# Three-block transformer forward pass with attention variants and PEER experts

A Trainium2 kernel in Tile, and a series of changes to it. Each change is traced through the code, then its result is given.

`Stream` loads weight tiles into four `raw` slots and cuts each into F32R high and low parts, and `mm3` forms a projection from three matmuls per contraction block. Between projections `Background.tick` advances generators such as `chunk`, which resumes `rope`, and `head`; a bare `yield` ends a generator's turn for that tick, so each of these makes one step per tick. PSUM is divided by tag into four `acc`, two `h` and two `m` banks; ScalarE and VectorE empty them, and the attention values of layers 0 and 1 are kept in `jd`. Data dependencies between engines are tracked through the tiles, a slot is reused only after the last reader of its earlier tile, and `body` runs under `tc.manual_schedule()`, which keeps the order in which the code issues work.

## The inputs

The reference program's inputs, by name, type and shape:

~~~text
x: float32 [1, 256, 1024]
ln_g: float32 [2, 2, 1024]
ln_b: float32 [2, 2, 1024]
w_qkv_a: float32 [1, 1024, 3072]
w_o_a: float32 [1, 1024, 1024]
lambda_qk_a: float32 [1, 4, 64]
subln_g_a: float32 [1, 128]
w_kv_b: float32 [1024, 2048]
w_q_b: float32 [1, 1024, 1024]
w_o_b: float32 [1, 1024, 1024]
peer_w_q: float32 [2, 1024, 1024]
peer_sub_keys: float32 [2, 8, 2, 128, 64]
peer_u: float32 [2, 16384, 1024]
peer_v: float32 [2, 16384, 1024]
attn_pre_norm_2: float32 [1, 1024]
attn_post_norm_2: float32 [1, 1024]
w_in_2: float32 [1, 1024, 7168]
conv_w_2: float32 [1, 4, 1024]
conv_b_2: float32 [1, 1024]
w_rg_a_2: float32 [1, 4, 256, 256]
b_rg_a_2: float32 [1, 1024]
w_rg_i_2: float32 [1, 4, 256, 256]
b_rg_i_2: float32 [1, 1024]
lru_lambda_2: float32 [1, 1024]
w_branch_attn_2: float32 [1, 1024, 1024]
w_branch_lru_2: float32 [1, 1024, 1024]
w_out_2: float32 [1, 1024, 1024]
mlp_pre_norm_2: float32 [1, 1024]
mlp_post_norm_2: float32 [1, 1024]
w_mlp_up_2: float32 [1, 1024, 4096]
w_mlp_down_2: float32 [1, 4096, 1024]
~~~

## The kernel

This version passes the check below. Parts that the changes do not touch are left out, as marked.

~~~python
import math
from contextlib import ExitStack
import numpy as np
import concourse.bass as bass
import concourse.tile as tile
from concourse import mybir
F32 = mybir.dt.float32
F32R = mybir.dt.float32r
F16 = mybir.dt.float16
U16 = mybir.dt.uint16
I32 = mybir.dt.int32
AF = mybir.ActivationFunctionType
ALU = mybir.AluOpType
AX = mybir.AxisListType
P = 128
D = 1024
T = 256
NB = 2
KD = D // P
ALPHA = (2.0 * 2) ** 0.25
NEG = -1e30
LOWEST = -3.4028234663852886e38
GSCALE = 2.0 ** 14
NJ = 4
PARTS = 3
DEFER = 6
ROUTE_US = 1.25
GROUP_US = 1.65
GSPLIT = 112
class Stream:
    def __init__(self, nc, raw, parts, srcs, ahead, split_ahead):
        self.nc, self.raw, self.parts, self.srcs = nc, raw, parts, srcs
        self.ahead, self.split_ahead = ahead, split_ahead
        self.loaded, self.cut, self.used = [], [], 0
        self.own, self.extra = {}, 0
    def load(self, upto):
        while len(self.loaded) < min(upto, len(self.srcs)):
            i = len(self.loaded)
            t = self.raw.tile([P, 1024], F32, tag="raw", name=f"raw{i}")
            self.nc.sync.dma_start(t, self.srcs[i])
            self.loaded.append(t)
    def split(self, upto, oldest):
        while len(self.cut) < min(upto, len(self.srcs)):
# ... lines 44 to 52 left out
            hi = pool.tile([P, 1024], F32R, tag="hi" + n, name=f"hi{i}")
            lo = pool.tile([P, 1024], F32R, tag="lo" + n, name=f"lo{i}")
# ... lines 55 to 58 left out
    def next(self):
        i = self.used
        self.used += 1
        self.load(i + 1 + self.ahead)
        self.split(i + 1 + self.split_ahead + self.extra, i)
        got = self.cut[i]
        self.cut[i] = None
        return got
    def keep(self, first, count, pool):
        for i in range(self.used + first, self.used + first + count):
            assert i >= len(self.cut)
            self.own[i] = pool
class Background:
    def __init__(self):
        self.live, self.owed, self.taken, self.budget = [], {}, 0, 0.0
    def add(self, gen):
        self.live.append(gen)
    def two_banks(self):
        while self.taken == 2:
            yield
        self.taken += 1
    def tick(self):
        self.taken, budget = 0, self.budget
        for g in list(self.live):
            spent = self.owed.pop(g, 0.0)
            while spent < budget or budget == 0.0:
                try:
                    cost = next(g)
                except StopIteration:
                    self.live.remove(g)
                    break
                if cost is None or budget == 0.0:
                    spent = budget
                    break
                spent += cost
            if g in self.live:
                self.owed[g] = spent - budget
    def drain(self):
        while self.live:
            self.tick()
class Kernel:
    def __init__(self, tc, ctx, a):
# ... lines 101 to 103 left out
        self.const = ctx.enter_context(tc.tile_pool(name="const", bufs=1))
        self.psp = ctx.enter_context(tc.tile_pool(name="psp", bufs=1, space=bass.MemoryType.PSUM))
        self.dram = ctx.enter_context(tc.tile_pool(name="dram", bufs=1, space=bass.MemoryType.DRAM))
        raw = ctx.enter_context(tc.tile_pool(name="raw", bufs=4))
        parts = ctx.enter_context(tc.tile_pool(name="parts", bufs=PARTS))
# ... lines 109 to 111 left out
        self.xh = c.tile([P, KD, T], F32R, tag="xh", name="xh")
        self.xl = c.tile([P, KD, T], F32R, tag="xl", name="xl")
        self.passed = []
        self.jd = c.tile([P, NB, D], F32, tag="jd", name="jd")
        self.eps = {}
        for eps in (1e-5, 1e-6):
            self.eps[eps] = c.tile([P, 1], F32, tag=f"eps{eps}", name=f"eps{eps}")
            self.nc.gpsimd.memset(self.eps[eps], eps)
        self.ident = c.tile([P, P], F32, tag="ident", name="ident")
        self.nc.sync.dma_start(self.ident, a["c_ident"])
    def ps(self, tag):
        self.n += 1
        return self.psp.tile([P, 512], F32, tag=tag, name=f"ps_{tag}{self.n}", bufs={"acc": 4, "h": 2, "m": 2}[tag])
    def mm3(self, out, lh, ll, rh, rl, start, stop):
        mm = self.nc.tensor.matmul
        mm(out, lh, rh, start=start, stop=False)
        mm(out, lh, rl, start=False, stop=False)
        mm(out, ll, rh, start=False, stop=stop)
    def part(self, hi, lo, src):
        self.nc.scalar.copy(hi, src)
        self.nc.vector.tensor_sub(lo, src, hi)
    def proj_t(self, xh, xl, banks="h"):
        hi, lo = self.st.next()
        hi = hi.rearrange("p (k n) -> p k n", k=KD)
        lo = lo.rearrange("p (k n) -> p k n", k=KD)
        o = self.ps(banks)[:, :T]
        for k in range(KD):
            rh, rl = (x[k // 2][:, k % 2] if isinstance(x, tuple) else x[:, k] for x in (xh, xl))
            self.mm3(o, hi[:, k], lo[:, k], rh, rl, k == 0, k == KD - 1)
        return o
    def mm_n(self, acc, xh, xl, hi, lo, start, stop):
        mm = self.nc.tensor.matmul
        for x, w, a, b in ((xh, hi, start, False), (xh, lo, False, False), (xl, hi, False, stop)):
            for half in range(2):
                mm(acc[half], x, w[:, half * 512 : half * 512 + 512], start=a, stop=b)
    def proj_n(self, xh, xl, count, pool, defer, ready=None):
        self.st.keep(count - defer, defer, pool)
        acc, held = None, []
# ... lines 150 to 167 left out
        return acc
    def proj_half(self, xh, xl, dst, banks="h"):
        acc = [self.ps(banks) for _ in range(NB)]
        mm = self.nc.tensor.matmul
# ... lines 172 to 184 left out
    def junction(self, first):
        ctx = ExitStack()
        jp = ctx.enter_context(self.tc.tile_pool(name=f"j{self.n}", bufs=1, side="right", reuse_waits="tile"))
        self.n += 1
        self.st.keep(first, NJ, jp)
        return ctx
# ... lines 191 to 206 left out
    def rsqrt(self, pool, out, v, eps, scale=1.0):
        nc = self.nc
        x, y, z = (pool.tile([P, 1], F32, tag=f"rs_{c}", name=f"rs{c}{self.n}", bufs=2) for c in "xyz")
        self.n += 1
        nc.scalar.activation(y, v, AF.Ln, scale=scale, bias=self.eps[eps])
        nc.scalar.activation(y, y, AF.Exp, scale=-0.5)
        nc.vector.tensor_scalar(x, v, scale, eps, ALU.mult, ALU.add)
        yield
        nc.vector.scalar_tensor_tensor(z, y, y, x, ALU.mult, ALU.mult)
        nc.vector.tensor_scalar(z, z, -0.5, 1.5, ALU.mult, ALU.add)
        nc.vector.tensor_tensor(out, y, z, ALU.mult)
        yield
    def bcast(self, pool, src, tag):
        t = pool.tile([P, D], F32, tag=tag, name=f"{tag}{self.n}")
        self.n += 1
        self.nc.sync.dma_start(t, src.unsqueeze(0).to_broadcast([P, D]))
        return t
    def gains(self, pool, tag, *srcs, late=None):
        t = pool.tile([P, len(srcs), D], F32, tag=tag, name=f"gains{self.n}")
        self.n += 1
        for i, src in enumerate(srcs):
            load = lambda i=i, src=src: self.nc.sync.dma_start(t[:, i], src.unsqueeze(0).to_broadcast([P, D]))
            if late is None:
                load()
            else:
                late.append(load)
        return [t[:, i] for i in range(len(srcs))]
    def transposed(self, b, h, src, dst=None):
        ps = self.ps("m")
        for j in range(4):
            k = h * 4 + j
            self.nc.tensor.transpose(ps[:, j * P : j * P + P], src[:, k * P : k * P + P], self.ident)
        v = ps.rearrange("p (k t) -> p k t", k=4)
        sl = (slice(None), slice(h * 4, h * 4 + 4), slice(b * P, b * P + P))
        xh, xl = dst or (self.xh, self.xl)
        self.part(xh[sl], xl[sl], v)
    def norm(self, pool, b, acc, x, g, beta):
        nc = self.nc
        y = pool.tile([P, D], F32, tag="ln_y", name=f"lny{self.n}", bufs=2)
        st = pool.tile([P, 2, 6], F32, tag="ln_s", name=f"lns{self.n}", bufs=2)
        mv = pool.tile([P, 2], F32, tag="ln_m", name=f"lnm{self.n}", bufs=2)
        r = pool.tile([P, 1], F32, tag="ln_r", name=f"lnr{self.n}", bufs=2)
# ... lines 249 to 264 left out
    def layer_norm(self, pool, acc, x, g, beta, after=None):
# ... lines 266 to 274 left out
        self.half_pass(0, tiles)
        u1 = after(1) if after else x[:, 1]
        for h in range(2):
            self.transposed(1, h, u1)
# ... lines 279 to 301 left out
    def plan_peer(self, layer):
        a = self.a
        return [x[layer, i] for x, n in ((a["peer_w_q"], 8), (a["peer_u"], P), (a["peer_v"], P)) for i in range(n)]
    def layer0(self, pool_x):
        nc, tc, a = self.nc, self.tc, self.a
        with ExitStack() as ctx:
            one = ctx.enter_context(tc.tile_pool(name="l0", bufs=1))
            tctx = ctx.enter_context(ExitStack())
            two = tctx.enter_context(tc.tile_pool(name="l0b", bufs=2))
            nc.scalar.preload_act_table_set("natural_log_exp_and_others")
            xt = one.tile([P, KD, T], F32, tag="xt", name="xt0")
# ... lines 313 to 316 left out
            for i in range(4):
                sl = (slice(None), slice(2 * i, 2 * i + 2))
                self.part(self.xh[sl], self.xl[sl], xt[sl])
                if i < 2:
                    self.st.split(i + 1, 0)
            cos = one.tile([P, T], F32, tag="cos", name="cos0")
            sin = one.tile([P, T], F32, tag="sin", name="sin0")
            nc.sync.dma_start(cos, a["c_cos"])
            nc.sync.dma_start(sin, a["c_sin"])
            ones = one.tile([P, P], F32, tag="ones", name="ones0")
            nc.gpsimd.memset(ones, 1.0 / P)
            lp = one.tile([P, 4, 64], F32, tag="lp", name="lp0")
            nc.sync.dma_start(lp.rearrange("p a b -> p (a b)"), a["lam"].unsqueeze(0).to_broadcast([P, 256]))
            gcol = one.tile([P, 1], F32, tag="gcol", name="gcol0")
            nc.sync.dma_start(gcol, a["subln"])
            nc.vector.tensor_scalar(gcol, gcol, 0.8, None, ALU.mult)
            lprod = one.tile([P, 2, 64], F32, tag="lprod", name="lprod0")
            ls = one.tile([P, 2], F32, tag="ls", name="ls0")
            lam = one.tile([P, 1], F32, tag="lamc", name="lam0")
            nc.vector.tensor_tensor(lprod, lp[:, 0:4:2], lp[:, 1:4:2], ALU.mult)
            nc.vector.tensor_reduce(ls, lprod, AX.X, ALU.add)
            nc.scalar.activation(ls, ls, AF.Exp)
            nc.vector.tensor_tensor(lam, ls[:, 0:1], ls[:, 1:2], ALU.subtract)
            nc.vector.tensor_scalar(lam, lam, 0.8 - 0.6 * math.exp(0.0), None, ALU.add)
            x = pool_x.tile([P, NB, D], F32, tag="x", name="x0")
            oh = one.tile([P, KD, T], F32R, tag="oh", name="oh0")
            ol = one.tile([P, KD, T], F32R, tag="ol", name="ol0")
            v = self.jd
            halves, past, done = set(), set(), set()
            def rope(o, n):
                z = two.tile([P, T], F32, tag="z", name=f"z{n}")
                sw = two.tile([P, T], F32, tag="sw", name=f"sw{n}", bufs=4)
                mc = two.tile([P, T], F32, tag="mc", name=f"mc{n}", bufs=4)
                r = two.tile([P, T], F32, tag="rr", name=f"rr{n}", bufs=4)
                nc.scalar.copy(z, o)
                nc.vector.tensor_tensor(mc, o, cos, ALU.mult)
                for q in range(4):
                    to, src = slice(32 * q, 32 * q + 32), slice(32 * (q ^ 1), 32 * (q ^ 1) + 32)
                    nc.gpsimd.tensor_tensor(sw[to], z[src], sin[src], ALU.mult)
                yield
                nc.vector.tensor_tensor(r, mc, sw, ALU.add)
                yield r
            def scores(q, k):
                s = [self.ps("acc") for _ in range(2)]
                for qb in range(NB):
                    for m in range(2):
                        rows = slice(64 * m, 64 * m + 64)
                        nc.tensor.matmul(
                            s[m][:, P * qb : P * qb + P * (qb + 1)],
                            q[rows, qb * P : qb * P + P],
                            k[rows, : P * (qb + 1)],
                            start=True,
                            stop=True,
                            tile_position=(64 * m, 0),
                        )
                return s
            def head(h, s):
                blocks = (slice(0, P), slice(P, 3 * P))
                p = two.tile([P, 2, 3 * P], F32, tag="p", name=f"p{h}", bufs=3)
                aa = two.tile([P, 3, P], F32, tag="aa", name=f"aa{h}", bufs=3)
                mx = two.tile([P, 2, 2], F32, tag="mx", name=f"mx{h}", bufs=4)
                sm = two.tile([P, 2, 2], F32, tag="sm", name=f"sm{h}", bufs=4)
                for m in range(2):
                    late = s[m][:64, 64:448].rearrange("p (a b) -> p a b", b=64)[:, 0:5:4]
                    nc.vector.memset(late, NEG)
                    for qb in range(NB):
                        nc.vector.tensor_reduce(mx[:, qb, m : m + 1], s[m][:, blocks[qb]], AX.X, ALU.max)
                nc.vector.tensor_scalar(mx, mx, -0.125, None, ALU.mult)
                yield
                for m in range(2):
                    for qb in range(NB):
                        nc.scalar.activation(
                            p[:, m, blocks[qb]],
                            s[m][:, blocks[qb]],
                            AF.Exp,
                            bias=mx[:, qb, m : m + 1],
                            scale=0.125,
                            accum_out=sm[:, qb, m : m + 1],
                        )
                past.add(h)
# ... lines 397 to 399 left out
                af = aa.rearrange("p a b -> p (a b)")
                for qb in range(NB):
                    c = blocks[qb]
                    nc.vector.tensor_scalar(p[:, 1, c], p[:, 1, c], sm[:, qb, 1:2], None, ALU.mult)
                    nc.vector.scalar_tensor_tensor(af[:, c], p[:, 0, c], sm[:, qb, 0:1], p[:, 1, c], ALU.mult, ALU.subtract)
                yield
                yield from self.bg.two_banks()
# ... lines 407 to 410 left out
                ast = two.tile([P, 3 * P], F32, tag="ast", name=f"ast{h}", bufs=6)
                nc.scalar.copy(ast, at[:, : 3 * P])
                yield
                while h // 4 not in halves:
                    yield
                yield from self.bg.two_banks()
                o = self.ps("m")[:, :T]
                dv = slice(h * P, h * P + P)
                nc.tensor.matmul(o, v[:, 0, dv], ast[:, :T], start=True, stop=False)
                nc.tensor.matmul(o[:, P:T], v[:, 1, dv], ast[:, T:], start=False, stop=True)
                sq = two.tile([P, T], F32, tag="sq", name=f"sq{h}", bufs=4)
                of = two.tile([P, T], F32, tag="of", name=f"of{h}", bufs=4)
                nc.scalar.activation(sq, o, AF.Square)
                nc.scalar.copy(of, o)
                yield
                yield from self.bg.two_banks()
                ms = self.ps("m")[:, :T]
                nc.tensor.matmul(ms, ones, sq, start=True, stop=True)
                yield
                rs = two.tile([P, T], F32, tag="rs", name=f"rs{h}")
                nc.scalar.activation(rs, ms, AF.Ln, bias=self.eps[1e-5])
                nc.scalar.activation(rs, rs, AF.Exp, scale=-0.5)
                nc.vector.scalar_tensor_tensor(of, of, gcol, rs, ALU.mult, ALU.mult)
                yield
                self.part(oh[:, h], ol[:, h], of)
                done.add(h)
            def chunk(h, parts):
                q, k = (next(r) for r in parts)
                yield
                yield
                self.bg.add(head(h, scores(q, k)))
            def qk_head(h):
                parts = []
                for i in "qk":
                    parts.append(rope(self.proj_t(self.xh, self.xl), f"{i}0{h}"))
                    next(parts[-1])
                    self.bg.tick()
                self.bg.add(chunk(h, parts))
            self.proj_half(self.xh, self.xl, v[:, :, :512])
            halves.add(0)
            nc.sync.dma_start(x, a["x"].rearrange("(b p) d -> p b d", p=P))
            for h in range(KD):
                qk_head(h)
            self.proj_half(self.xh, self.xl, v[:, :, 512:])
            halves.add(1)
            gb, bb = self.gains(one, "xt", a["ln_g"][0, 0], a["ln_b"][0, 0])
# ... lines 457 to 459 left out
            two = tctx.enter_context(tc.tile_pool(name="l0n", bufs=1, reuse_waits="tile"))
# ... lines 461 to 463 left out
    def layer1(self, spill):
        nc, tc, a = self.nc, self.tc, self.a
        mm = nc.tensor.matmul
        with ExitStack() as ctx:
            one = ctx.enter_context(tc.tile_pool(name="l1", bufs=1))
            tctx = ctx.enter_context(ExitStack())
            two = tctx.enter_context(tc.tile_pool(name="l1b", bufs=2))
            nc.scalar.preload_act_table_set("natural_log_exp_and_others")
            W = 3 * P
            mask = one.tile([P, W], F32, tag="mask", name="mask1")
            nc.sync.dma_start(mask, a["c_mask1"])
            tri = one.tile([P, 2, P], F32, tag="tri", name="tri1")
            nc.sync.dma_start(tri, a["c_tri"])
            oh = one.tile([P, KD, T], F32R, tag="oh", name="oh1")
            ol = one.tile([P, KD, T], F32R, tag="ol", name="ol1")
            x = one.tile([P, NB, D], F32, tag="x", name="x1")
            halves, past, done = set(), set(), set()
            def head(c, hh, z):
                n = f"1{c}{hh}"
                f32 = lambda t: two.tile([P, W], F32, tag=t, name=t + n)
                zm = two.tile([P, W], F32, tag="zm", name="zm" + n, bufs=4)
                nc.vector.tensor_tensor(zm, z[:, :W], mask, ALU.add)
                yield
                e = f32("e")
                nc.scalar.activation(e, zm, AF.Abs)
                nc.scalar.activation(e, e, AF.Exp, scale=-1.0)
                nc.scalar.activation(e, e, AF.Ln, bias=1.0)
                yield
                sp = f32("sp")
                nc.vector.scalar_tensor_tensor(sp, zm, 0.0, e, ALU.max, ALU.add)
                yield
                r = self.ps("acc")
                mm(r[:, :W], tri[:, 0], sp, start=True, stop=False)
                mm(r[:, P : 2 * P], tri[:, 1], sp[:, 2 * P :], start=False, stop=True)
                yield
                w = two.tile([P, W], F32, tag="w", name="w" + n, bufs=10)
                nc.vector.tensor_tensor(w, zm, r[:, :W], ALU.subtract)
                yield
                nc.scalar.activation(w, w, AF.Exp)
                past.add((c, hh))
                yield
                while c // 4 not in halves:
                    yield
                yield from self.bg.two_banks()
                o = self.ps("m")[:, :T]
                v, dv = self.jd, slice(c * P, c * P + P)
                mm(o, v[:, 0, dv], w[:, :T], start=True, stop=False)
                mm(o[:, P:T], v[:, 1, dv], w[:, T:], start=False, stop=True)
                yield
                rows = slice(64 * hh, 64 * hh + 64)
                self.part(oh[rows, c], ol[rows, c], o[rows])
                done.add((c, hh))
            def chunk(c, k, q):
                zs = [self.ps("acc") for _ in range(2)]
                for hh in range(2):
                    r = slice(64 * hh, 64 * hh + 64)
                    mm(zs[hh][:, :T], k[r, :P], q[r], start=True, stop=True, tile_position=(64 * hh, 0))
                for hh in range(2):
                    r = slice(64 * hh, 64 * hh + 64)
                    mm(zs[hh][:, T:W], k[r, P:], q[r, P:], start=True, stop=True, tile_position=(64 * hh, 0))
                for hh in range(2):
                    self.bg.add(head(c, hh, zs[hh]))
                yield
            halves.add(0)
            nc.sync.dma_start(x, spill)
            for c in range(KD):
                k, q = (two.tile([P, T], F32, tag=t, name=f"{t}1{c}") for t in "kq")
                nc.scalar.copy(k, self.proj_t(self.xh, self.xl))
                self.bg.tick()
                nc.scalar.activation(q, self.proj_t(self.xh, self.xl), AF.Copy, scale=0.125)
                self.bg.tick()
                self.bg.add(chunk(c, k, q))
            self.proj_half(self.xh, self.xl, self.jd[:, :, 512:])
            halves.add(1)
            gb = self.bcast(one, a["ln_g"][1, 0], "lng")
# ... lines 539 to 542 left out
            two = tctx.enter_context(tc.tile_pool(name="l1n", bufs=1, reuse_waits="tile"))
# ... lines 544 to 546 left out
    def peer(self, layer, spill, begin):
        nc, tc, a = self.nc, self.tc, self.a
        mm = nc.tensor.matmul
        H = self.dram.tile([P, P, T], F32, tag="H", name=f"H{layer}", bufs=1)
        gctx, lctx, rctx = ExitStack(), ExitStack(), ExitStack()
        G = []
        hl, ring = [], self.jd.rearrange("p a d -> p (a d)")
        def fetch(upto):
            while len(hl) < min(upto, P // 2):
                n = len(hl)
                c = n % 3 * 512
                hl.append(ring[:, c : c + 512].rearrange("p (a t) -> p a t", a=2))
                nc.scalar.dma_start(hl[n], H[:, 2 * n : 2 * n + 2])
        with ExitStack() as ctx:
            one = ctx.enter_context(tc.tile_pool(name=f"u1{layer}", bufs=1))
            two = ctx.enter_context(tc.tile_pool(name=f"u2{layer}", bufs=2))
            rp = rctx.enter_context(tc.tile_pool(name=f"r{layer}", bufs=1, side="right"))
            iota = one.tile([P, P], F16, tag="iota", name=f"iota{layer}")
            iotak = rp.tile([P, 16, 8], F16, tag="iotak", name=f"iotak{layer}")
            sk = rp.tile([P, 8, P], F32, tag="sk", name=f"sk{layer}")
# ... lines 567 to 569 left out
            IX = [rp.tile([P, 2, 16, 8], U16, tag=f"ix{b}", name=f"ix{layer}{b}") for b in range(NB)]
            PO = [rp.tile([P, 16, 8], U16, tag=f"po{b}", name=f"po{layer}{b}") for b in range(NB)]
            GS = [rp.tile([P, 16, 8], F32, tag=f"gs{b}", name=f"gs{layer}{b}") for b in range(NB)]
            twice = lambda v: v.rearrange("p (t r) -> p t r", r=2)
            *IDT, GH, GL = (twice(ring[:, 1024 + 256 * i : 1280 + 256 * i].bitcast(F16)) for i in range(4))
            halves = {0}
            def top16(vals, idx, src, w):
                nc.vector.max(vals[:, :8], src)
                nc.vector.max_index(idx[0], vals[:, :8], src)
                nc.vector.match_replace(w, vals[:, :8], src, LOWEST)
                nc.vector.max(vals[:, 8:], w)
                nc.vector.max_index(idx[1], vals[:, 8:], w)
            scores = {}
            def score():
                for h in range(8):
# ... lines 585 to 590 left out
                    qt = rp.tile([P, T], F32, tag="qt", name=f"qt{layer}{h}", bufs=2)
# ... lines 592 to 601 left out
            def routing():
                for h in range(8):
# ... lines 604 to 606 left out
                    for b in range(NB):
                        vt = rp.tile([P, 2, 16], F32, tag="vt", name=f"vt{layer}{h}{b}")
                        scr = rp.tile([P, 512], F32, tag="scr", name=f"scr{layer}{h}{b}")
# ... lines 610 to 619 left out
                        gs = rp.tile([P, 16], F32, tag="gs16", name=f"gs16{layer}{h}{b}")
# ... lines 621 to 630 left out
                for b in range(NB):
                    gm = rp.tile([P, 1, 8], F32, tag="gm", name=f"gm{layer}{b}")
# ... lines 633 to 638 left out
                for b in range(NB):
                    sm = rp.tile([P, 8], F32, tag="gsum", name=f"gsum{layer}{b}")
# ... lines 641 to 644 left out
                    for c in range(2):
                        pu = rp.tile([P, 16, 8], U16, tag="pu", name=f"pu{layer}{b}{c}")
                        pf = rp.tile([P, 16, 8], F16, tag="pf", name=f"pf{layer}{b}{c}")
                        xf = rp.tile([P, 16, 8], F16, tag="xf", name=f"xf{layer}{b}{c}")
# ... lines 649 to 654 left out
                        idf = rp.tile([P, 16, 8], F32, tag=f"idf{c}", name=f"idf{layer}{b}{c}")
                        yield 0.5
                        for k in (0, 8):
                            e = rp.tile([P, 8, 16, 8], F16, tag="scr", name=f"e{layer}{b}{c}{k}")
# ... lines 659 to 684 left out
                    gsc = rp.tile([P, P], F32, tag="gsc", name=f"gsc{layer}{b}")
# ... lines 686 to 691 left out
                for c, first, end in ((gctx, GSPLIT, P), (lctx, 0, GSPLIT)):
                    gp = c.enter_context(tc.tile_pool(name=f"g{layer}{first}", bufs=1, side="right"))
                    G.append((gp.tile([P, end - first, T], F32, tag="G", name=f"G{layer}{first}"), first, end))
                oh = {}
                for q in range(T // 4 + 2):
                    if q < T // 4:
                        t = slice(4 * q, 4 * q + 4)
                        full = [P, 4, P // 2, 2]
                        oh1 = one.tile(full, F16, tag="oh1", name=f"oh1{layer}{q}")
                        oh[q] = two.tile([P, 3, 4, P], F16, tag="oh3", name=f"oh3{layer}{q}", bufs=3)
# ... lines 702 to 726 left out
            hp = ctx.enter_context(tc.tile_pool(name=f"u3{layer}", bufs=2))
            def store(i):
                if i in hs:
                    nc.sync.dma_start(H[:, 2 * i : 2 * i + 2], hs.pop(i))
# ... lines 731 to 733 left out
            for i in range(P):
                o = self.proj_t(self.xh, self.xl)
                if i % 2 == 0:
                    hs[i // 2] = hp.tile([P, 2, T], F32, tag="hs", name=f"hs{layer}{i}")
# ... lines 738 to 746 left out
        with ExitStack() as ctx:
            vx = ctx.enter_context(tc.tile_pool(name=f"vx{layer}", bufs=1, reuse_waits="tile"))
            vctx = ctx.enter_context(ExitStack())
            two = vctx.enter_context(tc.tile_pool(name=f"v2{layer}", bufs=3, reuse_waits="tile"))
# ... lines 751 to 753 left out
            def weigh():
                i = len(wl)
                fetch(i // 2 + 3)
                w = ring[:, 1536 + i % 2 * T : 1536 + (i % 2 + 1) * T]
                pool, n = (two, "") if i < last else (lp, str(i))
                wh, wo = (pool.tile([P, T], F32R, tag=t + n, name=f"{t}{layer}{i}") for t in ("wh", "wo"))
                g, first, _ = G[0 if i >= GSPLIT else 1]
                nc.vector.tensor_tensor(w, g[:, i - first], hl[i // 2][:, i % 2], ALU.mult)
                wl.append((wh, wo))
                return wh, wo, w
# ... lines 764 to 768 left out
            for i in range(P):
                if i == GSPLIT:
                    lctx.close()
                    j = self.junction(P - i)
                    lp = lctx.enter_context(tc.tile_pool(name=f"ln{layer}", bufs=1, side="right", reuse_waits="tile"))
# ... lines 774 to 777 left out
                if i == P // 2:
                    xr = vx.tile([P, NB, D], F32, tag="xr", name=f"xr{layer}")
# ... lines 780 to 797 left out
            tp = ctx.enter_context(tc.tile_pool(name=f"n{layer}", bufs=1, reuse_waits="tile"))
# ... lines 799 to 803 left out
    def mean_square(self, pool, out, halves, eps):
        nc = self.nc
        junk = pool.tile([P, 512], F32, tag="ms_j", name=f"msj{self.n}", bufs=2)
        ss = pool.tile([P, 2], F32, tag="ms_s", name=f"mss{self.n}", bufs=2)
        for h in range(2):
            nc.scalar.activation(junk, halves[h], AF.Square, accum_out=ss[:, h : h + 1])
        yield
        nc.vector.tensor_tensor(ss[:, 0:1], ss[:, 0:1], ss[:, 1:2], ALU.add)
        yield from self.rsqrt(pool, out, ss[:, 0:1], eps, 1.0 / D)
    def pre_norm(self, pool, x, gain):
        nc = self.nc
        r = pool.tile([P, 1], F32, tag="pn_r", name=f"pnr{self.n}", bufs=2)
        u = pool.tile([P, D], F32, tag="ln_y", name=f"pnu{self.n}", bufs=2)
# ... lines 817 to 826 left out
    def post_norm(self, pool, acc, x, gain, out=None):
        nc = self.nc
        r = pool.tile([P, 1], F32, tag="qn_r", name=f"qnr{self.n}", bufs=2)
        u = pool.tile([P, D], F32, tag="qn_u", name=f"qnu{self.n}", bufs=2)
# ... lines 831 to 841 left out
    def softplus_neg(self, pool, out, lam):
        nc = self.nc
        e, y, y2, acc = (pool.tile([P, KD], F32, tag=f"sp_{c}", name=f"sp_{c}") for c in ("e", "y", "y2", "a"))
# ... lines 845 to 859 left out
    def block2(self, spill):
# ... lines 861 to 863 left out
        keep = outer.enter_context(tc.tile_pool(name="b2o", bufs=1))
        with ExitStack() as ctx:
            one = ctx.enter_context(tc.tile_pool(name="b2", bufs=1))
            two = ctx.enter_context(tc.tile_pool(name="b2b", bufs=2))
            W = 3 * P
            kn = one.tile([P, NB, D], F32, tag="kn", name="kn2")
            rr, aa = ([one.tile([P, 2, T], F32, tag=f"{t}{i}", name=f"{t}{i}2") for i in range(4)] for t in ("rr", "aa"))
            gl, ii, xc, gg, ga = (one.tile([P, KD, T], F32, tag=t, name=t + "2") for t in ("gl", "ii", "xc", "gg", "ga"))
            cos = one.tile([P, NB, 16], F32, tag="cos", name="cos2")
            sin = one.tile([P, NB, 16], F32, tag="sin", name="sin2")
            nc.sync.dma_start(cos, a["c_cos2"])
            nc.sync.dma_start(sin, a["c_sin2"])
            cv = one.tile([P, KD, 8], F32, tag="cv", name="cv2")
            nc.sync.dma_start(cv, a["cols2"])
            mask = one.tile([P, W], F32, tag="mask", name="mask2")
            nc.sync.dma_start(mask, a["c_mask2"])
            qk = [self.jd, kn]
            v = keep.tile([P, NB, D], F32, tag="vh", name="v2")
            ah = one.tile([P, KD, T], F32R, tag="ah", name="ah2")
            al = one.tile([P, KD, T], F32R, tag="al", name="al2")
            blocks = (slice(0, P), slice(P, W))
            finished, gated, gelus, lru_out = set(), set(), set(), []
            def rope(t, half):
                for b in range(NB):
                    z = t[:, b, half * 512 : half * 512 + 512].rearrange("p (h d) -> p h d", h=4)
                    x1, x2 = z[:, :, :16], z[:, :, 16:32]
                    c, s = (y[:, b : b + 1].to_broadcast([P, 4, 16]) for y in (cos, sin))
                    m = [one.tile([P, 4, 16], F32, tag=f"rm{j}", name=f"rm{j}{self.n}{b}") for j in range(4)]
                    for o, (i, j) in zip(m, ((x1, c), (x2, s), (x2, c), (x1, s))):
                        nc.vector.tensor_tensor(o, i, j, ALU.mult)
                    nc.vector.tensor_tensor(x1, m[0], m[1], ALU.subtract)
                    nc.vector.tensor_tensor(x2, m[2], m[3], ALU.add)
                self.n += 1
            def head(h):
                n = f"2{h}"
                d = slice(h * P, h * P + P)
                pt = self.ps("acc")
                for i in range(2):
                    for b in range(NB):
                        c = (2 * i + b) * P
                        nc.tensor.transpose(pt[:, c : c + P], qk[i][:, b, d], self.ident)
                yield
                th = two.tile([P, 2, T], F32, tag="th", name="th" + n)
                nc.scalar.copy(th.rearrange("p a b -> p (a b)"), pt)
                yield
                s = self.ps("acc")
                for qb in range(NB):
                    q, k = slice(qb * P, qb * P + P), slice(0, (qb + 1) * P)
                    mm(s[:, blocks[qb]], th[:, 0, q], th[:, 1, k], start=True, stop=True)
                yield
                sm = two.tile([P, W], F32, tag="sm", name="sm" + n)
                p = two.tile([P, W], F32, tag="p", name="p" + n)
                mx = two.tile([P, 2], F32, tag="mx", name="mx" + n)
                su = two.tile([P, 2], F32, tag="su", name="su" + n)
                nc.vector.tensor_tensor(sm, s[:, :W], mask, ALU.add)
                scale = P ** -0.5
                for qb in range(NB):
                    nc.vector.tensor_reduce(mx[:, qb : qb + 1], sm[:, blocks[qb]], AX.X, ALU.max)
                nc.vector.tensor_scalar(mx, mx, -scale, None, ALU.mult)
                yield
                for qb in range(NB):
                    nc.scalar.activation(
                        p[:, blocks[qb]], sm[:, blocks[qb]], AF.Exp, bias=mx[:, qb : qb + 1], scale=scale, accum_out=su[:, qb : qb + 1]
                    )
                yield
                nc.vector.reciprocal(su, su)
                for qb in range(NB):
                    nc.vector.tensor_scalar(p[:, blocks[qb]], p[:, blocks[qb]], su[:, qb : qb + 1], None, ALU.mult)
                yield
                yield
                yield from self.bg.two_banks()
                at = self.ps("m")
                for i in range(3):
                    c = slice(i * P, i * P + P)
                    nc.tensor.transpose(at[:, c], p[:, c], self.ident)
                yield
                pt = two.tile([P, W], F32, tag="pt", name="pt" + n)
                nc.scalar.copy(pt, at[:, :W])
                yield
                yield from self.bg.two_banks()
                o = self.ps("m")[:, :T]
                mm(o, v[:, 0, d], pt[:, :T], start=True, stop=False)
                mm(o[:, P:T], v[:, 1, d], pt[:, T:], start=False, stop=True)
                yield
                self.part(ah[:, h], al[:, h], o)
                finished.add(h)
            def lru():
                decay = one.tile([P, KD], F32, tag="decay", name="decay2")
                lam = one.tile([P, KD], F32, tag="lam", name="lam2")
# ... lines 953 to 958 left out
                for i in range(4 + 3):
# ... lines 960 to 972 left out
                    if 0 <= i - 2 < 4:
                        sq[i - 2] = two.tile([P, 2, T], F32, tag="m2", name=f"m2{i - 2}")
# ... lines 975 to 985 left out
                for i in range(4 + 2):
# ... lines 987 to 993 left out
                    if i >= 2:
                        lh, ll = (one.tile([P, 2, T], F32R, tag=f"{t}{i - 2}", name=f"l{t}{i}") for t in ("rr", "aa"))
# ... lines 996 to 1001 left out
            def heads():
                for h in range(8):
                    self.bg.add(head(h))
                    yield
                    yield
            def project(dst, c):
                nc.scalar.copy(dst[:, c], self.proj_t(self.xh, self.xl))
# ... lines 1009 to 1016 left out
            for half in range(2):
                ch = one.tile([P, 4, T], F32R, tag="ch", name=f"ch{half}")
                cl = one.tile([P, 4, T], F32R, tag="cl", name=f"cl{half}")
                for j in range(4):
                    c = half * 4 + j
                    o = self.proj_t(self.xh, self.xl)
                    xp = two.tile([P, T + 3], F32, tag="xp", name=f"xp{c}")
# ... lines 1024 to 1066 left out
            xp = outer.enter_context(tc.tile_pool(name="b2x", bufs=1, side="right"))
            x = xp.tile([P, NB, D], F32, tag="x", name="x2")
            nc.sync.dma_start(x, spill)
            gains = self.gains(xp, "gains", a["attn_post_norm_2"][0], a["mlp_pre_norm_2"][0])
            mh = keep.tile([P, KD, T], F32R, tag="vh", name="mh2")
            ml = keep.tile([P, KD, T], F32R, tag="vl", name="ml2")
# ... lines 1073 to 1080 left out
        with ExitStack() as ctx:
            two = ctx.enter_context(tc.tile_pool(name="b2n", bufs=1, reuse_waits="tile"))
            late = ctx.enter_context(tc.tile_pool(name="b2d", bufs=1, reuse_waits="tile"))
# ... lines 1084 to 1098 left out
        with ExitStack() as ctx:
            one = ctx.enter_context(tc.tile_pool(name="mlp", bufs=1))
            two = ctx.enter_context(tc.tile_pool(name="mlpb", bufs=2))
            F = 32
            uh = one.tile([P, F, T], F32R, tag="uh", name="uh2")
            ul = one.tile([P, F, T], F32R, tag="ul", name="ul2")
            x = one.tile([P, NB, D], F32, tag="x", name="x3")
            nc.sync.dma_start(x, spill)
            gain = self.bcast(one, a["mlp_post_norm_2"][0], "gain")
            r0 = one.tile([P, NB, 512], F32, tag="r0", name="r0")
            squares = []
            for c in range(4, F + 1):
# ... lines 1111 to 1121 left out
                if c < F:
                    r = two.tile([P, T], F32, tag="r", name=f"r{c}")
# ... lines 1124 to 1129 left out
def body(tc, a, stop="all"):
    nc = tc.nc
    with ExitStack() as ctx:
        ctx.enter_context(tc.manual_schedule())
        k = Kernel(tc, ctx, a)
        with tc.tile_pool(name="xa", bufs=1) as px:
# ... lines 1136 to 1139 left out
            spill = k.dram.tile([P, NB, D], F32, tag="xs", name="xs")
# ... lines 1141 to 1149 left out
        def begin(pool, late):
            (pre,) = k.gains(pool, "pre", a["attn_pre_norm_2"][0], late=late)
            return lambda temps, x: lambda b: k.pre_norm(temps, x[:, b], pre)
# ... lines 1153 to 1157 left out
def layout(i):
    f = np.float32
    r = {}
    x = i["x"][0]
    r["x"] = x
    r["xT"] = np.ascontiguousarray(x.T.reshape(KD, P, T).transpose(1, 0, 2))
    def cols(w):
        return np.ascontiguousarray(w.reshape(KD, P, -1, P).transpose(2, 1, 0, 3)).reshape(-1, P, KD * P)
    def rows(w):
        return np.ascontiguousarray(w.reshape(-1, P, D))
    def halves(w):
        return np.ascontiguousarray(w.reshape(4, 2, P, 2, 512).transpose(3, 0, 2, 1, 4)).reshape(8, P, D)
    w = i["w_qkv_a"][0]
    r["w_qk0"] = cols(w[:, : 2 * D].reshape(D, 2, KD, P).transpose(0, 2, 1, 3).reshape(D, 2 * D))
# ... lines 1172 to 1175 left out
    r["ln_g"], r["ln_b"] = i["ln_g"], i["ln_b"]
    pos = np.arange(T, dtype=f)
    inv = (f(10000.0) ** (-np.arange(0, 64, 2, dtype=f) / f(64))).astype(f)
    ang = (pos[:, None] * inv[None, :]).astype(f)
    r["c_cos"] = np.ascontiguousarray(np.tile(np.cos(ang).T, (4, 1))).astype(f)
    r["c_sin"] = np.ascontiguousarray(np.concatenate([np.sin(ang).T, -np.sin(ang).T] * 2)).astype(f)
    r["c_ident"] = np.eye(P, dtype=f)
    r["c_iota"] = np.tile(np.arange(P).reshape(1, P), (P, 1)).astype(np.float16)
    r["c_iotak"] = np.tile(np.repeat(np.arange(16), 8).reshape(1, 16, 8), (P, 1, 1)).astype(np.float16)
# ... lines 1185 to 1188 left out
    r["w_o1"] = rows(i["w_o_b"][0])
    k, q = np.arange(P)[:, None], np.arange(P)[None, :]
    strict = np.where(k < q, 0.0, NEG).astype(f)
    r["c_mask1"] = np.concatenate([strict, np.zeros((P, P), f), strict], 1)
    r["c_tri"] = np.stack([(k >= q).astype(f), np.ones((P, P), f)], 1)
    w = i["w_in_2"][0]
    r["w_qkv2"] = np.concatenate([halves(w[:, j * D : (j + 1) * D]) for j in range(3)])
    r["w_in2"] = cols(w[:, 3 * D :])
    r["w_rg2"] = np.concatenate(
        [i[t][0].reshape(2, 2, 2, P, 2 * P).transpose(0, 3, 1, 2, 4).reshape(2, P, D) for t in ("w_rg_a_2", "w_rg_i_2")]
    )
    r["w_ba2"], r["w_bl2"] = cols(i["w_branch_attn_2"][0]), cols(i["w_branch_lru_2"][0])
    r["w_out2"] = rows(i["w_out_2"][0])
    w = i["w_mlp_up_2"][0]
    r["w_up2"] = np.concatenate([halves(w[:, :D])[:4], cols(w[:, 512:])])
    r["w_down2"] = rows(i["w_mlp_down_2"][0])
    c2 = [*i["conv_w_2"][0], i["conv_b_2"][0], i["b_rg_a_2"][0], i["b_rg_i_2"][0], i["lru_lambda_2"][0]]
    r["cols2"] = np.ascontiguousarray(np.stack(c2, 1).reshape(KD, P, 8).transpose(1, 0, 2))
    for t in ("attn_pre_norm_2", "attn_post_norm_2", "mlp_pre_norm_2", "mlp_post_norm_2"):
        r[t] = i[t]
    causal = np.where(k <= q, 0.0, NEG).astype(f).T
    r["c_mask2"] = np.concatenate([causal, np.zeros((P, P), f), causal], 1)
    inv = (f(500000.0) ** (-np.arange(0, 32, 2, dtype=f) / f(32))).astype(f)
    ang = (pos[:, None] * inv[None, :]).astype(f).reshape(NB, P, 16).transpose(1, 0, 2)
    r["c_cos2"], r["c_sin2"] = np.cos(ang).astype(f), np.sin(ang).astype(f)
    r["peer_w_q"] = np.stack([halves(i["peer_w_q"][l]) for l in range(2)])
    r["sub_keys"] = np.ascontiguousarray(i["peer_sub_keys"].transpose(0, 2, 4, 1, 3).reshape(2, P, D))
    r["peer_u"] = np.ascontiguousarray(i["peer_u"].reshape(2, P, P, KD, P).transpose(0, 1, 4, 3, 2)).reshape(2, P, P, KD * P)
    r["peer_v"] = i["peer_v"].reshape(2, P, P, D)
    return r
def kernel(**inputs):
    import concourse.bacc as bacc
    from concourse.bass_utils import run_bass_kernel_spmd
    nc = bacc.Bacc("TRN2", target_bir_lowering=False, num_devices=1)
    arrays = {k: np.ascontiguousarray(v) for k, v in layout({k: np.asarray(v) for k, v in inputs.items()}).items()}
    a = {k: nc.dram_tensor(k, v.shape, mybir.dt.from_np(v.dtype), kind="ExternalInput").ap() for k, v in arrays.items()}
    a["out"] = nc.dram_tensor("out", (T, D), F32, kind="ExternalOutput").ap()
    with tile.TileContext(nc) as tc:
        body(tc, a)
    r = run_bass_kernel_spmd(nc, [arrays], core_ids=[0])
    return r.results[0]["out"].reshape(1, T, D)
~~~

## The check

Each version is built for the chip and then run in the instruction-level simulator with its race detector on. The run must end, and the outputs must be finite and agree with the reference within bounds. A version can fail by a data race (a PSUM bank conflict among them), a semaphore race, a deadlock, NaN or inf, wrong values, a read of memory that it has not written, or a refusal by the build. The simulator fills memory that was never written with NaN and refuses most reads of bytes that still belong to an earlier tile. Tile gives a tile its slot at its first write; tiles of one tag take their slots in the order in which the code first writes them, while other ready work may be reordered; a deadlock over slots is found when the kernel is built.

## Change 1, to the kernel above

~~~diff
--- before.py
+++ after.py
@@ -323,6 +323,9 @@
             sin = one.tile([P, T], F32, tag="sin", name="sin0")
             nc.sync.dma_start(cos, a["c_cos"])
             nc.sync.dma_start(sin, a["c_sin"])
+            cosq, sinq = (one.tile([P, T], F32, tag=t, name=t + "0") for t in ("cosq", "sinq"))
+            nc.gpsimd.tensor_scalar(cosq, cos, 0.125, None, ALU.mult)
+            nc.gpsimd.tensor_scalar(sinq, sin, 0.125, None, ALU.mult)
             ones = one.tile([P, P], F32, tag="ones", name="ones0")
             nc.gpsimd.memset(ones, 1.0 / P)
             lp = one.tile([P, 4, 64], F32, tag="lp", name="lp0")
@@ -343,18 +346,18 @@
             ol = one.tile([P, KD, T], F32R, tag="ol", name="ol0")
             v = self.jd
             halves, past, done = set(), set(), set()
-            def rope(o, n):
-                z = two.tile([P, T], F32, tag="z", name=f"z{n}")
-                sw = two.tile([P, T], F32, tag="sw", name=f"sw{n}", bufs=4)
+            def rope(o, n, cos, sin):
+                z = two.tile([P, T], F32, tag="z", name=f"z{n}", bufs=4)
+                zs = two.tile([P, T], F32, tag="zs", name=f"zs{n}", bufs=4)
                 mc = two.tile([P, T], F32, tag="mc", name=f"mc{n}", bufs=4)
                 r = two.tile([P, T], F32, tag="rr", name=f"rr{n}", bufs=4)
                 nc.scalar.copy(z, o)
                 nc.vector.tensor_tensor(mc, o, cos, ALU.mult)
                 for q in range(4):
-                    to, src = slice(32 * q, 32 * q + 32), slice(32 * (q ^ 1), 32 * (q ^ 1) + 32)
-                    nc.gpsimd.tensor_tensor(sw[to], z[src], sin[src], ALU.mult)
-                yield
-                nc.vector.tensor_tensor(r, mc, sw, ALU.add)
+                    nc.gpsimd.dma_start(zs[32 * q : 32 * q + 32], z[32 * (q ^ 1) : 32 * (q ^ 1) + 32])
+                yield
+                nc.vector.tensor_tensor(zs, zs, sin, ALU.mult)
+                nc.vector.tensor_tensor(r, mc, zs, ALU.add)
                 yield r
             def scores(q, k):
                 s = [self.ps("acc") for _ in range(2)]
@@ -390,7 +393,6 @@
                             s[m][:, blocks[qb]],
                             AF.Exp,
                             bias=mx[:, qb, m : m + 1],
-                            scale=0.125,
                             accum_out=sm[:, qb, m : m + 1],
                         )
                 past.add(h)
@@ -435,6 +437,7 @@
                 self.part(oh[:, h], ol[:, h], of)
                 done.add(h)
             def chunk(h, parts):
+                yield
                 q, k = (next(r) for r in parts)
                 yield
                 yield
@@ -442,7 +445,7 @@
             def qk_head(h):
                 parts = []
                 for i in "qk":
-                    parts.append(rope(self.proj_t(self.xh, self.xl), f"{i}0{h}"))
+                    parts.append(rope(self.proj_t(self.xh, self.xl), f"{i}0{h}", *((cosq, sinq) if i == "q" else (cos, sin))))
                     next(parts[-1])
                     self.bg.tick()
                 self.bg.add(chunk(h, parts))
@@ -472,8 +475,10 @@
             W = 3 * P
             mask = one.tile([P, W], F32, tag="mask", name="mask1")
             nc.sync.dma_start(mask, a["c_mask1"])
-            tri = one.tile([P, 2, P], F32, tag="tri", name="tri1")
-            nc.sync.dma_start(tri, a["c_tri"])
+            tri = one.tile([P, 2, P], F32R, tag="tri", name="tri1")
+            tri_in = one.tile([P, 2, P], F32, tag="tri_in", name="tri_in1")
+            nc.sync.dma_start(tri_in, a["c_tri"])
+            nc.scalar.copy(tri, tri_in)
             oh = one.tile([P, KD, T], F32R, tag="oh", name="oh1")
             ol = one.tile([P, KD, T], F32R, tag="ol", name="ol1")
             x = one.tile([P, NB, D], F32, tag="x", name="x1")
@@ -481,7 +486,7 @@
             def head(c, hh, z):
                 n = f"1{c}{hh}"
                 f32 = lambda t: two.tile([P, W], F32, tag=t, name=t + n)
-                zm = two.tile([P, W], F32, tag="zm", name="zm" + n, bufs=4)
+                zm = two.tile([P, W], F32, tag="zm", name="zm" + n, bufs=6)
                 nc.vector.tensor_tensor(zm, z[:, :W], mask, ALU.add)
                 yield
                 e = f32("e")
@@ -492,9 +497,14 @@
                 sp = f32("sp")
                 nc.vector.scalar_tensor_tensor(sp, zm, 0.0, e, ALU.max, ALU.add)
                 yield
+                sh, sl = (two.tile([P, W], F32R, tag=t, name=t + n) for t in ("sh", "sl"))
+                self.part(sh, sl, sp)
+                yield
                 r = self.ps("acc")
-                mm(r[:, :W], tri[:, 0], sp, start=True, stop=False)
-                mm(r[:, P : 2 * P], tri[:, 1], sp[:, 2 * P :], start=False, stop=True)
+                mm(r[:, :W], tri[:, 0], sh, start=True, stop=False)
+                mm(r[:, :W], tri[:, 0], sl, start=False, stop=False)
+                mm(r[:, P : 2 * P], tri[:, 1], sh[:, 2 * P :], start=False, stop=False)
+                mm(r[:, P : 2 * P], tri[:, 1], sl[:, 2 * P :], start=False, stop=True)
                 yield
                 w = two.tile([P, W], F32, tag="w", name="w" + n, bufs=10)
                 nc.vector.tensor_tensor(w, zm, r[:, :W], ALU.subtract)
@@ -1178,7 +1188,7 @@
     inv = (f(10000.0) ** (-np.arange(0, 64, 2, dtype=f) / f(64))).astype(f)
     ang = (pos[:, None] * inv[None, :]).astype(f)
     r["c_cos"] = np.ascontiguousarray(np.tile(np.cos(ang).T, (4, 1))).astype(f)
-    r["c_sin"] = np.ascontiguousarray(np.concatenate([np.sin(ang).T, -np.sin(ang).T] * 2)).astype(f)
+    r["c_sin"] = np.ascontiguousarray(np.concatenate([-np.sin(ang).T, np.sin(ang).T] * 2)).astype(f)
     r["c_ident"] = np.eye(P, dtype=f)
     r["c_iota"] = np.tile(np.arange(P).reshape(1, P), (P, 1)).astype(np.float16)
     r["c_iotak"] = np.tile(np.repeat(np.arange(16), 8).reshape(1, 16, 8), (P, 1, 1)).astype(np.float16)
~~~

The change moves the 0.125 factor from layer 0's `Exp` into `cosq` and `sinq`, swaps partition blocks in `rope` by DMA into `zs`, and feeds layer 1's `tri` product as F32R parts `sh` and `sl`. Two things are to be checked: whether the bias `mx` and the unscaled `Exp` still give the same normalised weights, and whether each row of `zs` meets the right sign in `sin`.

The scores come from `q` rotated with `cosq` and `sinq`, so they already carry 0.125, and the line that multiplies `mx` by -0.125 makes the bias minus one eighth of their maximum. `Exp` then gives exp(s - max/8), with s the former scaled score. That bias is one number per row, block and map, and `accum_out=sm[:, qb, m : m + 1]` sums the same exponentials, so its factor stands in `p` and in the sum alike and the ratio is unchanged. The top exponent is 7/8 of the maximum, which fp32 holds up to a maximum near 101; columns set to `NEG` give 0.

Block q of `zs` receives block `q ^ 1` of `z` and meets block q of `sin`. Block 0 takes z block 1 times -sin; block 1 takes z block 0 times +sin. Formerly `sin[src]` supplied those same signs. Head h's `zs` pair is last read in the second tick of head h+1, so four tiles share four slots.

In layer 1 three pairs of heads hold `zm` at once, in six slots.

Verdict: it passes the check.

Result: the version passed the check.

## Change 2, to the kernel above

~~~diff
--- before.py
+++ after.py
@@ -472,8 +472,10 @@
             W = 3 * P
             mask = one.tile([P, W], F32, tag="mask", name="mask1")
             nc.sync.dma_start(mask, a["c_mask1"])
-            tri = one.tile([P, 2, P], F32, tag="tri", name="tri1")
-            nc.sync.dma_start(tri, a["c_tri"])
+            tri = one.tile([P, 2, P], F32R, tag="tri", name="tri1")
+            tri_in = one.tile([P, 2, P], F32, tag="tri_in", name="tri_in1")
+            nc.sync.dma_start(tri_in, a["c_tri"])
+            nc.scalar.copy(tri, tri_in)
             oh = one.tile([P, KD, T], F32R, tag="oh", name="oh1")
             ol = one.tile([P, KD, T], F32R, tag="ol", name="ol1")
             x = one.tile([P, NB, D], F32, tag="x", name="x1")
@@ -481,7 +483,7 @@
             def head(c, hh, z):
                 n = f"1{c}{hh}"
                 f32 = lambda t: two.tile([P, W], F32, tag=t, name=t + n)
-                zm = two.tile([P, W], F32, tag="zm", name="zm" + n, bufs=4)
+                zm = two.tile([P, W], F32, tag="zm", name="zm" + n, bufs=6)
                 nc.vector.tensor_tensor(zm, z[:, :W], mask, ALU.add)
                 yield
                 e = f32("e")
@@ -492,9 +494,14 @@
                 sp = f32("sp")
                 nc.vector.scalar_tensor_tensor(sp, zm, 0.0, e, ALU.max, ALU.add)
                 yield
+                sh, sl = (two.tile([P, W], F32R, tag=t, name=t + n) for t in ("sh", "sl"))
+                self.part(sh, sl, sp)
+                yield
                 r = self.ps("acc")
-                mm(r[:, :W], tri[:, 0], sp, start=True, stop=False)
-                mm(r[:, P : 2 * P], tri[:, 1], sp[:, 2 * P :], start=False, stop=True)
+                mm(r[:, :W], tri[:, 0], sh, start=True, stop=False)
+                mm(r[:, :W], tri[:, 0], sl, start=False, stop=False)
+                mm(r[:, P : 2 * P], tri[:, 1], sh[:, 2 * P :], start=False, stop=False)
+                mm(r[:, P : 2 * P], tri[:, 1], sl[:, 2 * P :], start=False, stop=True)
                 yield
                 w = two.tile([P, W], F32, tag="w", name="w" + n, bufs=10)
                 nc.vector.tensor_tensor(w, zm, r[:, :W], ALU.subtract)
~~~

The change makes layer 1's `tri` an F32R copy of a loaded `tri_in`, splits `sp` into `sh` and `sl` one step before four matmuls into `r`, and gives `zm` six slots. Two things are to be checked: whether `zm` has enough slots for heads that now take one more step, and whether the start and stop flags of the four matmuls accumulate every term into `r`.

Each pass over `c` makes two ticks. `chunk(c)` adds its two heads in the first tick of pass c+1, and they write `zm` in the second. Then `e`, `sp`, the split, the matmuls into `r` and `nc.vector.tensor_tensor(w, zm, r[:, :W], ALU.subtract)` follow one tick apart, so this last reader of `zm` falls in the first tick of pass c+4. By then the heads of c+1 and c+2 have written too: three pairs, six tiles. The heads of c+3 write in the second tick of pass c+4, after the subtraction has released two slots. `bufs=6` covers it.

`r` is one 2 KiB bank. The first matmul has `start=True` and writes all 384 columns; the other three have `start=False`. The Trainium skill's page "PSUM — Partial Sum Buffer" states that a matmul without the first flag adds where the written bit is set, and the first one set it on every column used later. So `sl` is added over 384 columns, and both `tri[:, 1]` products over columns 128 to 255. The 0 and 1 entries of `tri` survive the F32R copy.

Verdict: it passes the check.

Result: the version passed the check.

## Change 3, on top of change 1

~~~diff
--- before.py
+++ after.py
@@ -383,8 +383,7 @@
                     late = s[m][:64, 64:448].rearrange("p (a b) -> p a b", b=64)[:, 0:5:4]
                     nc.vector.memset(late, NEG)
                     for qb in range(NB):
-                        nc.vector.tensor_reduce(mx[:, qb, m : m + 1], s[m][:, blocks[qb]], AX.X, ALU.max)
-                nc.vector.tensor_scalar(mx, mx, -0.125, None, ALU.mult)
+                        nc.vector.tensor_reduce(mx[:, qb, m : m + 1], s[m][:, blocks[qb]], AX.X, ALU.max, negate=True)
                 yield
                 for m in range(2):
                     for qb in range(NB):
~~~

The change drops the multiplication of `mx` by -0.125 in layer 0's `head` and has the max reductions write negated results instead. Two things are to be checked: whether `mx` is in the same units as the scores that the unscaled `Exp` reads, and whether every column of `mx` that serves as a bias is written, negated, by a reduction over the masked scores.

In the version it starts from, `q` is rotated with `cosq` and `sinq`, which hold 0.125 times the tables, and `k` with `cos` and `sin`. The scores in `s[m]` are therefore already scaled by 0.125, and `Exp` reads them without a `scale`. The reductions run over the same `s[m][:, blocks[qb]]`, so the bias is now minus the maximum of exactly the numbers it is added to. The largest exponent in each row is 0, its exponential is 1, and the sum in `sm` is at least 1.

`mx` has shape `[P, 2, 2]`, four columns. The loops over two values of `m` and two of `qb` write `mx[:, qb, m : m + 1]` once for each, every time with `negate=True`, and the four activations read the same four columns as `bias`. For each `m`, `nc.vector.memset(late, NEG)` is issued on VectorE before both reductions, and the tracked dependency on the bank keeps it first. No row is wholly masked, because columns 0 to 63 of each block stay untouched, so each maximum is a real score.

Verdict: it passes the check.

Result: the version passed the check.

## Change 4, on top of change 2

~~~diff
--- before.py
+++ after.py
@@ -483,7 +483,7 @@
             def head(c, hh, z):
                 n = f"1{c}{hh}"
                 f32 = lambda t: two.tile([P, W], F32, tag=t, name=t + n)
-                zm = two.tile([P, W], F32, tag="zm", name="zm" + n, bufs=6)
+                zm = two.tile([P, W], F32, tag="zm", name="zm" + n, bufs=4)
                 nc.vector.tensor_tensor(zm, z[:, :W], mask, ALU.add)
                 yield
                 e = f32("e")
~~~

The change lowers the number of `zm` slots in layer 1's `head` from six to four and leaves the split into `sh` and `sl` in place. Two things are to be checked: whether a slot of `zm` is released by the subtraction into `w` before a fifth head's first write needs it, and whether the `acc` banks read by that write are freed in time for later matmuls.

Each pass over `c` makes two ticks, and a head makes one step per tick. The heads of c = 0 write `zm` in pass 1, second tick; then come `e` and `sp` in pass 2, the split and the matmuls into `r` in pass 3, and the subtraction into `w` in pass 4, first tick. The heads of c = 1 write in pass 2, second tick. The heads of c = 2 write in pass 3, second tick, one tick before the first subtraction, when c = 0 and c = 1 hold all four slots.

Both instructions are on `nc.vector`, issued in code order, and the Trainium skill's page "PSUM — Partial Sum Buffer" calls the VectorE queue strict FIFO. The fifth write waits for a slot that only a subtraction behind it can release.

The `acc` banks close with it. Two hold the scores of c = 2, which only the stalled mask additions read. Two hold `r` of c = 0, which only the blocked subtractions read. With four of four taken, the matmuls of `chunk` for c = 3 get no bank, and the build cannot proceed.

Verdict: it deadlocks.

Result: the version deadlocked.

~~~text
DeadlockException: Deadlock detected!
Tile zm120_11151 (needed by I-11152, InstTensorTensor from kernel.py::487) is waiting for a slot of tag 'zm' of pool 'l1b' (bufs=4); all of that tag's slots are held by zm100_10957, zm101_10959, zm110_11045, zm111_11047.
Tile raw314_11333 (needed by I-11334, InstDMACopy from kernel.py::40) is waiting for a slot of tag 'raw' of pool 'raw' (bufs=4); all of that tag's slots are held by raw310_11105, raw311_11157, raw312_11215, raw313_11269.
Tile ps_acc330_11209 (needed by I-11211, InstMatmult from kernel.py::527) is waiting for a slot of tag 'acc' of pool 'psp' (bufs=4); all of that tag's slots are held by ps_acc324_11099, ps_acc325_11100, ps_acc327_11137, ps_acc328_11142.
If the tiles on a line above must be live at the same time, raise bufs= for their tag or give some of them another tag.
[cut]
~~~

## Change 5, on top of change 3

~~~diff
--- before.py
+++ after.py
@@ -392,6 +392,7 @@
                             s[m][:, blocks[qb]],
                             AF.Exp,
                             bias=mx[:, qb, m : m + 1],
+                            scale=0.125,
                             accum_out=sm[:, qb, m : m + 1],
                         )
                 past.add(h)
@@ -436,7 +437,6 @@
                 self.part(oh[:, h], ol[:, h], of)
                 done.add(h)
             def chunk(h, parts):
-                yield
                 q, k = (next(r) for r in parts)
                 yield
                 yield
~~~

The change puts `scale=0.125` back on layer 0's `Exp` and removes the first `yield` of `chunk`. Two things are to be checked: whether the factor 0.125 reaches the scores exactly once, given `cosq`, `sinq` and the bias `mx`, and whether `rope`'s vector work on `zs` stays ordered after the DMAs that fill it when `chunk` resumes it one step earlier.

`cosq` and `sinq` are 0.125 times `cos` and `sin`, and `qk_head` passes them to `rope` for "q". The scores in `s[m]` thus carry 0.125 before any softmax step, and `mx` is minus their maximum. The restored `scale=0.125` multiplies them again, so `Exp` computes exp(s/64 - max), where s is the raw product of `q` and `k`; the computation needs s/8. The bias is constant along a row and cancels against the sum in `sm`, but the second factor changes the differences between scores. Each weight ratio becomes its eighth root, so both attention maps are far too flat, and their difference, on which every later layer depends, is wrong.

The removed `yield` does no harm. `chunk` now resumes `rope` in the first tick of head h+1. The multiplication of `zs` by `sin` reads what the four DMAs write, and that tracked dependency makes VectorE wait for their completion at whatever tick it is issued. Three `zs` tiles are then live against four slots. All values stay finite, and the attention output is numerically wrong.

Verdict: it gives wrong values.

Result: the version gave wrong values.

~~~text
output 0 (1, 256, 1024): relative error 6.179e-01 (under 2e-2 is asked for); farthest at (0, 85, 566): -3.479749917984009 for 1.8097524642944336
~~~

## Change 6, on top of change 3

~~~diff
--- before.py
+++ after.py
@@ -485,7 +485,7 @@
             def head(c, hh, z):
                 n = f"1{c}{hh}"
                 f32 = lambda t: two.tile([P, W], F32, tag=t, name=t + n)
-                zm = two.tile([P, W], F32, tag="zm", name="zm" + n, bufs=6)
+                zm = two.tile([P, W], F32, tag="zm", name="zm" + n, bufs=4)
                 nc.vector.tensor_tensor(zm, z[:, :W], mask, ALU.add)
                 yield
                 e = f32("e")
~~~

The change reduces `zm` in layer 1's `head` from six slots to four, with the step that computes `sh` and `sl` kept. Two things are to be checked: whether two slots each suffice for `sh` and `sl` until the matmuls into `r` have read them, and whether no head's first write of `zm` must wait for a read that is issued after it.

Number a head's steps by tick: `zm` is written in step 1, `e` in 2, `sp` in 3, `sh` and `sl` in 4, the four matmuls into `r` run in 5, and `nc.vector.tensor_tensor(w, zm, r[:, :W], ALU.subtract)` in 6. A new pair of heads starts every two ticks. One pair's `sh` and `sl` are written in its tick 4 and read in tick 5; the next pair writes its own in tick 6. Two slots of each tag suffice.

`zm` lives from step 1 to step 6. With pairs starting at ticks 1, 3 and 5, the third pair needs its slots at tick 5, while the first pair is only at its matmuls and the second at step 3. Those two pairs hold all four slots. The first release is the subtraction at tick 6, on the same VectorE queue.

`tc.manual_schedule()` leaves that subtraction behind the third pair's `nc.vector.tensor_tensor(zm, z[:, :W], mask, ALU.add)`. The write waits for a slot, the slot for the subtraction, and the subtraction for the write. Nothing on that queue can move, so the build finds a deadlock.

Verdict: it deadlocks.

Result: the version deadlocked.

~~~text
DeadlockException: Deadlock detected!
Tile zm120_11163 (needed by I-11164, InstTensorTensor from kernel.py::489) is waiting for a slot of tag 'zm' of pool 'l1b' (bufs=4); all of that tag's slots are held by zm100_10969, zm101_10971, zm110_11057, zm111_11059.
Tile raw314_11345 (needed by I-11346, InstDMACopy from kernel.py::40) is waiting for a slot of tag 'raw' of pool 'raw' (bufs=4); all of that tag's slots are held by raw310_11117, raw311_11169, raw312_11227, raw313_11281.
Tile ps_acc330_11221 (needed by I-11223, InstMatmult from kernel.py::529) is waiting for a slot of tag 'acc' of pool 'psp' (bufs=4); all of that tag's slots are held by ps_acc324_11111, ps_acc325_11112, ps_acc327_11149, ps_acc328_11154.
If the tiles on a line above must be live at the same time, raise bufs= for their tag or give some of them another tag.
[cut]
~~~
